# A change to a kernel

A Trainium2 kernel in raw Bass. Each change is traced through the code before it is run; then its result is given, and at the end why.

## The inputs

From the reference program:

~~~python
D_MODEL = 1024
BATCH = 1
SEQ = 256
DEPTH = 1
PLE_DIM = 256
MLA_HEADS = 8
MLA_NOPE_DIM = 64
MLA_ROPE_DIM = 32
MLA_V_DIM = 64
Q_LORA_RANK = 384
KV_LORA_RANK = 256
SB_HEADS = 8
SB_HEAD_DIM = 64
MLA_WIDTH = MLA_HEADS * MLA_V_DIM
SB_WIDTH = SB_HEADS * SB_HEAD_DIM
MIX_WIDTH = MLA_WIDTH + SB_WIDTH
IN_SPLITS = (Q_LORA_RANK,
             Q_LORA_RANK + KV_LORA_RANK,
             Q_LORA_RANK + KV_LORA_RANK + MLA_ROPE_DIM,
             Q_LORA_RANK + KV_LORA_RANK + MLA_ROPE_DIM + SB_WIDTH,
             Q_LORA_RANK + KV_LORA_RANK + MLA_ROPE_DIM + 2 * SB_WIDTH)
IN_COLS = Q_LORA_RANK + KV_LORA_RANK + MLA_ROPE_DIM + 3 * SB_WIDTH
ROPE_THETA = 10000.0
Q_BLOCK = 128
N_EXPERTS = 32
TOP_K = 4
D_FF = 1024
SWIGLU_LIMIT = 7.0
SWIGLU_ALPHA = 1.702
EXPERT_BLOCK = 128
RMS_EPS = 1e-6
MAX_POS_OFFSET = 4096
N_ATTN_HEADS = 8
HEAD_DIM = 64
D_ATTN = N_ATTN_HEADS * HEAD_DIM
MOBA_BLOCK = 256
MOBA_TOPK = 3
Q_CHUNK = 16
N_BUCKETS = 32
MAX_DISTANCE = 128
def setup_inputs(seed=0):
    out = dict(first_inputs(seed))
    for name, value in second_inputs(seed + 1).items():
        if name != "x":
            out[name + "_2"] = value
    return out
def setup_inputs(seed=0):
    import zlib
    import numpy as np
    out = dict(_drawn_inputs(seed))
    spreads = {}
    factors = {'b_gu': 8.0,
     'b_dn': 8.0,
     'g_ple': 6.768,
     'b_r_2': 23.438,
     'b_i_2': 8.0,
     'b_conv_ffn_2': 3.468}
    for name, (base, spread) in spreads.items():
        noise = np.random.default_rng([zlib.crc32(name.encode()), seed]).standard_normal(out[name].shape)
        drawn = base * np.exp(spread * noise) if base else spread * noise
        out[name] = __import__('jax').numpy.asarray(drawn.astype(out[name].dtype))
    for name, factor in factors.items():
        out[name] = (out[name] * factor).astype(out[name].dtype)
    return out
~~~

## The kernel

This version passes the check below. Parts that the changes do not touch are left out, as marked.

~~~python
import math
from contextlib import ExitStack
import numpy as np
import concourse.bass as bass
from concourse import mybir
F32 = mybir.dt.float32
F32R = mybir.dt.float32r
I32 = mybir.dt.int32
U32 = mybir.dt.uint32
ALU = mybir.AluOpType
ACT = mybir.ActivationFunctionType
AX = mybir.AxisListType
P = 128
T = 256
D = 1024
KD = D // P
NE = 32
# ... lines 18 to 50 left out
        self.sem, self.base, n = sem, {}, 0
# ... lines 52 to 59 left out
        self.sem, self.n = sem, 0
# ... lines 61 to 65 left out
class Banks:
    def __init__(self, full, out):
        self.full, self.out = full, out
        self.uses, self.next = [0] * 8, 0
    def take(self, b=None):
        if b is None:
            b = self.next
            self.next = (b + 1) % 8
        self.uses[b] += 1
        return b, self.uses[b] - 1
# ... lines 76 to 81 left out
    def emptied(self, use):
        return self.out[use[0]], use[1] + 1
def build_program(nc, I, out):
    ctx = ExitStack()
    with ctx:
        def sb(name, shape, dt=F32):
            return ctx.enter_context(nc.sbuf_tensor(name, shape, dt))
        def sem(name):
            return ctx.enter_context(nc.semaphore(name))
# ... lines 91 to 99 left out
        ident = sb("ident", [P, P])
# ... lines 101 to 106 left out
        ps = ctx.enter_context(nc.psum_tensor("ps", [P, 8, 512], F32))
# ... lines 108 to 116 left out
        def halves(buf):
# ... lines 118 to 155 left out
        yhi, ylo = ([Xf[:, 2048 + 1024 * j + 512 * i:2560 + 1024 * j + 512 * i] for i in range(2)] for j in range(2))
        S = [x.bitcast(F32) for x in Sr]
        junk_m = ar(2048, 1024)
        uhi, ulo = (Wf[:, 2048 * i:2048 * i + 2048].rearrange("p (t d) -> p t d", t=2) for i in range(2))
        GTr = [Wf[:, 4096 + 512 * i:4608 + 512 * i].rearrange("p (e t) -> p e t", e=2) for i in range(2)]
# ... lines 161 to 172 left out
        gT, gs, bdn = ar(10848, T), ar(11104, NE), ar(11136, D)
# ... lines 174 to 181 left out
        B0, B1 = halves(Bb)
        wbd = [ar(3072 + 512 * i, 4, P) for i in range(2)]
        S2 = ar(4096, 3072)
        T0, T1 = halves(S2)
# ... lines 186 to 197 left out
        rows, used = {}, [0, 0, 0, 0]
# ... lines 199 to 204 left out
        def stage_row(tile, name, src, n):
            rows[name] = (tile, used[tile])
# ... lines 207 to 217 left out
        n_staged = [sum(t == tile for t, _, _ in staged) for tile in range(4)]
        def col(name, k=0):
            tile, r = rows[name]
# ... lines 221 to 225 left out
        for i, v in enumerate([ring[:, 2 * j:2 * j + 2, :].rearrange("p a n -> p (a n)") for j in range(4)] + [ar(12288, 4096), ar(16384, 4096)]):
# ... lines 227 to 233 left out
        def load(src, n_cols, place=None, **shape):
            i = place
            if place is None:
# ... lines 237 to 245 left out
        def slot(n, a=None):
            v = places[loads[n][2]]
            return v if a is None else v[:, 0:a[0] * a[1]].rearrange("p (a b) -> p a b", a=a[0])
# ... lines 249 to 307 left out
        order = {n: s for s, n in enumerate(SPL)}
        s_land = [sem(f"s_land{i}") for i in range(len(places))]
        BK = Banks([sem(f"s_full{b}") for b in range(8)], [sem(f"s_out{b}") for b in range(8)])
        full, taken = BK.full, BK.out
# ... lines 312 to 318 left out
        s_scat = sem("s_scattered")
        act_own, dve_own = sem("s_act_own"), sem("s_dve_own")
        pool = Events(sem("s_pool"), zero=1, ident=1, mzero=2, msk=3, iota=1, one=1, tri=2, i32=1, ez=1, eoh=2, wz=1)
# ... lines 322 to 342 left out
        s_gate, s_gp, s_scale, s_uhi, s_ulo = sem("s_gates"), sem("d_gp"), sem("s_moe_scale"), sem("s_rows_hi"), sem("s_rows_lo")
        s_mk, s_sel, s_wg = sem("s_mask"), sem("s_sel"), sem("s_router_weights")
        s_uT = [sem("s_uT_dve"), sem("s_uT_act")]
        s_m1 = sem("s_most")
        s_used = sem("s_ring_used")
        s_glu, s_lin, s_sig, s_actv = sem("s_glu"), sem("s_lin"), sem("s_sig"), sem("s_actv")
# ... lines 349 to 354 stand in the diff
        s_sigm, s_hple = sem("s_ple_gate"), sem("s_h_scaled")
        s_xc, s_log_a = sem("s_conv"), sem("s_log_a")
        s_ri, s_decay, s_tanh, s_root2, s_gelu = (sem("s_" + n) for n in ("r_i", "decay", "tanh", "root", "gelu"))
        s_var = sem("s_one_minus")
        lru = Events(sem("s_lru_pool"), ix=1, av2=1, it=1)
        s_xfree, s_r0, s_u0 = sem("s_x_free"), sem("s_ffn_root0"), sem("s_ffn_rows0")
# ... lines 361 to 363 left out
        take, takes = BK.take, BK.takes
        U_c3 = take()
        U_xT = takes(4)
        U_qk = takes(2)
        U_q0 = (U_qk[0], take(0))
        U_rs = take()
        U_qk += takes(2)
        U_c = takes(3)
        U_a = [[take(5), None], [None, None]]
        U_z0, U_z1 = [take(6), take(7)], [[take(0), take(1)], [take(2), take(3)]]
        U_a[0][1], U_a[1] = take(4), [take(6), take(7)]
        U_rb = take(3)
        U_v = [take(0), take(1)]
        U_cT = [take(b) for b in (2, 4, 5)]
        U_uq = [[take(3), take(6)], [take(7), take(2)]]
        U_ukv = [[take(5), take(4)], [take(0), take(1)]]
        U_hq, U_hk = [take(b) for b in (3, 6, 7, 2)], [take(b) for b in (5, 4, 0, 1)]
        BK.next = 5
# ... lines 382 to 387 left out
        U_o = [takes(2) for _ in range(2)]
        U_mT = takes(2)
        U_uT = [takes(2) for _ in range(2)]
        U_l = takes(2)
        U_pos = takes(2)
        GB, LB, DB, TB = 4, 5, 6, 7
        U_gath = {(0, i): take(i) for i in range(4)}
        U_up, U_dn, U_turn, U_pT, U_gs = {}, {}, {}, {}, {}
        U_y, used_at = None, {}
# ... lines 397 to 403 stand in the diff
                plan_place(x // 2)
            if x == 1:
                U_turn[0] = take(TB)
            if x in (2, 3):
                U_gath[1, 2 * x - 4] = take(TB)
            if x == BDN:
                U_gT = take(TB)
            U_up[x] = (take(0), take(1)) if x == 1 else (take(GB), take(LB))
# ... lines 412 to 417 left out
            for j in range(4):
                n_used += j < 3
                for n, _, _ in L_dn[x - 1][2 * j:2 * j + 2]:
                    used_at[n] = (s_used, n_used) if j < 3 else BK.filled(U_dn[x - 1])
            if x == 1:
                U_y = [[take(0), take(1)], [take(2), take(3)]]
            if x == MOST:
                U_most = take(TB)
            if x in (2, 3):
                U_gath[1, 2 * x - 3] = take(TB)
            if 4 <= x < NE - 4:
                U_gath[x // 4 + 1, x % 4] = take(TB)
            U_turn[x] = take(TB)
            if x == EMB - 1:
                U_pp0 = take(TB)
            if x == EMB:
                U_pp = [[take(TB) for _ in range(2)] for _ in range(2)]
        plan_down(NE - 1)
        for j in range(4):
            n_used += j < 3
            for n, _, _ in L_dn[NE - 1][2 * j:2 * j + 2]:
                used_at[n] = (s_used, n_used) if j < 3 else BK.filled(U_dn[NE - 1])
        BK.next = 4
        U_hT = takes(4)
        U_pg = [[None, None], [None, None]]
        for n in range(2):
            for t in range(2):
                U_pg[t][n] = take()
# ... lines 446 to 450 left out
        U_rsb = take()
        U_q2 += takes(3)
        U_gr = takes(4)
        U_t0, U_t1 = takes(2), [takes(2) for _ in range(2)]
# ... lines 455 to 458 left out
        U_mix = [takes(2) for _ in range(2)]
        U_aT = takes(2)
        U_fT = [takes(2) for _ in range(2)]
        U_cv = takes(44)
        U_dd = [takes(2) for _ in range(2)]
# ... lines 464 to 479 left out
        pair_free[15] = BK.filled(U_y[1][1])
# ... lines 481 to 494 left out
        def whole(use, n=512):
# ... lines 496 to 502 left out
        def h_moe(t, n):
            return BK.emptied(U_y[t][n])
# ... lines 505 to 507 left out
        def _(e):
# ... lines 509 to 512 left out
            for n, (dst, src, i, before, _) in enumerate(loads):
                if n == L_gu[OVX + 1][0]:
                    e.wait_ge(s_over, 1)
                    most = e.value_load(over, min_val=0, max_val=T)
                    with e.If(most >= CAP + 1):
                        e.wait_ge(*BK.filled(U_dn[OVX - 1]))
# ... lines 519 to 548 left out
            for t in range(2):
                for n in range(2):
                    c = slice(n * 512, (n + 1) * 512)
# ... lines 552 to 556 left out
        def _(e):
            e.memset(ident[:, :], 0.0).then_inc(pool.sem, 1)
            e.wait_ge(*pool["zero", 0])
            e.affine_select(out=ident[:, :], in_=ident[:, :], compare_op=ALU.not_equal, fill=1.0, base=0,
# ... lines 561 to 564 left out
            for m, (op, fill) in enumerate(((ALU.is_ge, NEG), (ALU.is_gt, NEG), (ALU.is_gt, 0.0))):
# ... lines 566 to 612 left out
            for n, q in enumerate((32, 96)):
                b = bgu2[q:q + 32]
                e.tensor_tensor(b, braw[q:q + 32], b.bitcast(F32), ALU.subtract).then_inc(s_blo, 1)
# ... lines 616 to 624 left out
            e.wait_ge(*BK.filled(U_dn[NE - 1]))
# ... lines 626 to 657 left out
        def _(e):
# ... lines 659 to 663 left out
            def split(s):
# ... lines 665 to 668 left out
                e.activation(halved(s)[0], loads[n][0], ACT.Copy).then_inc(s_hi, 1)
            def first_split(half):
                k = slice(4 * half, 4 * half + 4)
                e.wait_ge(*((s_first, 16) if half == 0 else (s_land[0], 16)))
                e.activation(halved(0)[0][:, k], loads[0][0][:, k], ACT.Copy).then_inc((s_hi0, s_hi)[half], 1)
# ... lines 674 to 684 left out
            def half_mean(name, t):
                e.wait_ge(*squares[name, 2 * t])
                e.activation(halfc[:, t:t + 1], ss[:, 2 * t:2 * t + 1], ACT.Identity, scale=1.0 / D,
# ... lines 688 to 703 left out
            def q_columns(i):
                e.wait_ge(*BK.filled(U_qk[i]))
                e.activation(qsT[:, 2 * i:2 * i + 2, :], in_two(U_qk[i]), ACT.Copy).then_inc(taken[U_qk[i][0]], 1)
            for m, x in enumerate(U_q0):
                e.wait_ge(*BK.filled(x))
                e.activation(qsT[:, m, :], whole(x, T), ACT.Copy).then_inc(taken[x[0]], 1)
# ... lines 710 to 732 left out
            for t in range(2):
                e.wait_ge(*BK.filled(U_a[t][0]))
                e.activation(prow[:, t, 0:384], whole(U_a[t][0], 384), ACT.Copy,
                             scale=r0[:, t:t + 1]).then_inc(taken[U_a[t][0][0]], 1)
# ... lines 737 to 748 left out
            e.activation(R8, ps[0:8, U_rb[0], :], ACT.Copy).then_inc(taken[U_rb[0]], 1)
# ... lines 750 to 754 left out
            e.activation(halved(10)[0][:, 0], loads[SPL[10]][0][:, 0], ACT.Copy).then_inc(s_hi10, 1)
            e.activation(halved(10)[0][:, 1], loads[SPL[10]][0][:, 1], ACT.Copy).then_inc(s_hi, 1)
            split(11)
            for t in range(2):
                e.wait_ge(*BK.filled(U_v[t]))
                e.activation(vs[:, t, :], whole(U_v[t]), ACT.Copy, scale=r0[:, t:t + 1]).then_inc(taken[U_v[t][0]], 1)
            e.wait_ge(sticks, 1)
            e.activation(L[:, 0:1024], L[:, 0:1024], ACT.Exp).then_inc(weights, 1)
            for t in range(2):
                for c in range(2):
                    e.wait_ge(*BK.filled(U_uq[t][c]))
                    e.wait_ge(*normed["c", 0])
                    e.activation(qrow[:, t, c * 384:(c + 1) * 384], whole(U_uq[t][c], 384), ACT.Copy,
                                 scale=rs[:, t:t + 1]).then_inc(taken[U_uq[t][c][0]], 1)
            split(12)
            for t in range(2):
                for c in range(2):
                    e.wait_ge(s_kh, 2 * t + c + 1)
                    src = ps[:, U_ukv[t][c][0], :].rearrange("p (h d) -> p h d", h=4)
                    e.activation(vh[:, t, 4 * c:4 * c + 4, :], src[:, :, 64:128], ACT.Copy,
                                 scale=rs[:, 2 + t:3 + t]).then_inc(taken[U_ukv[t][c][0]], 1)
            for dst, uses, banks in ((qT, U_hq, (1, 3)), (kT, U_hk, range(4))):
                for i in banks:
                    e.wait_ge(*BK.filled(uses[i]))
                    e.activation(dst[0:96, 2 * i:2 * i + 2, :], in_two(uses[i])[0:96],
                                 ACT.Copy).then_inc(taken[uses[i][0]], 1)
# ... lines 781 to 783 left out
            def weights_in(g):
                x = U_wl[g]
                e.wait_ge(*BK.filled(x))
                e.activation(Z[:, g * 512:(g + 1) * 512], whole(x), ACT.Copy).then_inc(taken[x[0]], 1)
# ... lines 788 to 797 left out
            for g in (3, 5):
                e.wait_ge(*BK.filled(U_wm[g]))
                e.activation(PT[:, g * 512:(g + 1) * 512], whole(U_wm[g]), ACT.Copy).then_inc(taken[U_wm[g][0]], 1)
# ... lines 801 to 813 left out
            e.activation(bgu2, braw, ACT.Copy).then_inc(s_bhi, 1)
# ... lines 815 to 818 left out
            e.activation(uTp[:, 0, :], whole(U_uT[0][0]), ACT.Copy).then_inc(taken[U_uT[0][0][0]], 1)
            def rows_hi(t, c):
                e.wait_ge(s_scale, t + 1)
                e.wait_ge(*pair14)
                e.activation(uhi[:, t, c].rearrange("q (i p) -> q i p", i=4), by_rows(h[:, t, c]), ACT.Copy,
                             scale=rs[:, t:t + 1]).then_inc(s_uhi, 1)
# ... lines 825 to 827 left out
            e.activation(halfc[:, 1:2], ss[:, 1:2], ACT.Identity, scale=1.0 / D, bias=epsc).then_inc(s_half.sem, 1)
            rows_hi(0, slice(0, 512))
            e.wait_ge(*BK.filled(U_uT[1][0]))
            e.activation(uTp[:, 2, :], whole(U_uT[1][0]), ACT.Copy).then_inc(taken[U_uT[1][0][0]], 1)
# ... lines 832 to 835 left out
            rows_hi(1, slice(0, 512))
            rows_hi(0, slice(512, 1024))
            rows_hi(1, slice(512, 1024))
            prime(ACT.Exp)
            def gather(j, i):
# ... lines 841 to 844 left out
                for a in range(2):
                    y = e.activation(xg[j % 2][:, 2 * i + a, :], ps[:, x[0], a * 256:(a + 1) * 256], ACT.Copy,
                                     scale=gp[:, 2 * i + a:2 * i + a + 1])
                y.then_inc(taken[x[0]], 1)
            def turn(x):
                if x >= 2:
                    e.wait_ge(*BK.filled(U_dn[x - 2]))
                e.wait_ge(*BK.filled(U_turn[x]))
                e.activation(actT[x % 2], ps[:, TB, :].rearrange("p (j m) -> p j m", j=4),
                             ACT.Copy).then_inc(taken[TB], 1)
            def gates(x):
                e.wait_ge(s_glu, x + 1)
                e.activation(sig, glu, ACT.Sigmoid, scale=1.702).then_inc(s_sig, 1)
            def place(i):
                e.wait_ge(*BK.filled(U_pT[i]))
                if i >= 2:
                    e.wait_ge(s_scat, 2 * i - 2)
                e.activation(GTr[i % 2], in_two(U_pT[i]), ACT.Copy).then_inc(taken[TB], 1)
            def down(x):
                e.wait_ge(*BK.filled(U_dn[x]))
# ... lines 865 to 871 stand in the diff
                    with e.Fori(0, MORE * NE) as r:
                        e.wait_ge(o_p, r * 6 + 1)
                        for k in range(KD):
                            e.activation(xo[:, k, :], ps[:, GB, k * CAP:(k + 1) * CAP], ACT.Copy,
                                         scale=gp[:, k:k + 1]).then_inc(o_a, 1)
                        e.wait_ge(o_p, r * 6 + 2)
                        e.activation(GTo, ps[:, DB, 0:T], ACT.Copy).then_inc(o_a, 1)
                        e.wait_ge(o_v, r * 14 + 11)
                        e.activation(sig, glu, ACT.Sigmoid, scale=1.702).then_inc(o_a, 1)
                        e.wait_ge(o_p, r * 6 + 4)
                        e.activation(actT[0], ps[:, TB, :].rearrange("p (j m) -> p j m", j=4), ACT.Copy).then_inc(o_a, 1)
                        e.wait_ge(o_p, r * 6 + 5)
                        e.activation(yb[0], ps[:, DB, :], ACT.Copy).then_inc(o_a, 1)
# ... lines 885 to 889 left out
            gates(0)
            for x in range(1, NE):
                if x == 1 or x % 2 == 0:
                    place(x // 2)
                if x == 1:
                    turn(0)
# ... lines 896 to 907 stand in the diff
                    e.wait_ge(*own.now())
                    e.activation(lam0, lam0, ACT.Exp, scale=-1.0).then_inc(own.sem, own.up())
                    e.wait_ge(*own.now())
                    e.activation(lam0, lam0, ACT.Ln, bias=1.0).then_inc(s_lam, 1)
                if x == MOST:
                    e.wait_ge(s_over, 1)
                    most = e.value_load(over, min_val=0, max_val=T)
                if x == EMB - 1:
                    e.wait_ge(*BK.filled(U_pp0))
                    e.activation(pT, in_two(U_pp0), ACT.Copy).then_inc(taken[TB], 1)
                if x == EMB:
                    for t in range(2):
                        for n in range(2):
                            e.wait_ge(*BK.filled(U_pp[t][n]))
                            e.activation(pp[:, t, n * 512:(n + 1) * 512], ps[:, TB, :], ACT.Copy).then_inc(taken[TB], 1)
                if x == OVX:
                    more_rounds()
            down(NE - 1)
            split(16)
            for c in range(2):
                x = U_y[1][c]
                e.wait_ge(*BK.filled(x))
                e.activation(h[:, 1, c * 512:(c + 1) * 512], whole(x), ACT.Copy).then_inc(taken[x[0]], 1)
            parts("ple", U_hT, xin[0], KD, lambda k: col("g_ple", k))
# ... lines 932 to 939 left out
            def gate_half(n):
                for t in range(2):
                    e.wait_ge(*BK.filled(U_pg[t][n]))
                    e.activation(u[:, t, n * 512:(n + 1) * 512], whole(U_pg[t][n]), ACT.Sigmoid,
                                 scale=rs[:, t:t + 1]).then_inc(taken[U_pg[t][n][0]], 1)
# ... lines 945 to 965 left out
            for t in range(2):
                e.activation(h[:, t, :], u[:, t, :], ACT.Copy, scale=rs[:, 2 + t:3 + t]).then_inc(s_hple, 1)
            for i in range(2):
                split(24 + i)
                e.wait_ge(*BK.filled(U_q2[i]))
                e.activation(q2[:, 2 * i:2 * i + 2, :], in_two(U_q2[i]), ACT.Copy).then_inc(taken[U_q2[i][0]], 1)
            split(26)
            for g, (dst, bias) in enumerate(((rg, "b_r_2"), (ig, "b_i_2"))):
# ... lines 974 to 983 left out
            e.activation(tv, rg, ACT.Tanh, scale=-1.0).then_inc(s_tanh, 1)
# ... lines 985 to 1001 left out
            for t in range(2):
                e.wait_ge(*BK.filled(U_v2[t]))
                e.activation(v2[:, t, :], whole(U_v2[t]), ACT.Copy, scale=rs[:, t:t + 1]).then_inc(taken[U_v2[t][0]], 1)
# ... lines 1005 to 1007 left out
            for c in range(4):
                e.wait_ge(s_lru, c + 1)
                e.activation(X[:, 0, 4 + c, :], xr[:, c, :], ACT.Copy).then_inc(x_hi.sem, 1)
            split(31)
            split(32)
            for k in (0, 2):
                e.wait_ge(*BK.filled(U_aT[k // 2]))
                e.activation(X[:, 0, k:k + 2, :], in_two(U_aT[k // 2]), ACT.Copy).then_inc(x_hi.sem, 1)
# ... lines 1016 to 1036 left out
            e.activation(u[:, 0, :], h[:, 0, :], ACT.Copy, scale=rs[:, 2:3]).then_inc(s_u0, 1)
            square_h(1)
            root(1, 3, D, squares["ffn", 1], ss[:, 1:2])
            for t in range(2):
                for i in range(2):
                    x = U_fT[t][i]
                    e.wait_ge(*BK.filled(x))
                    for j in range(4):
                        k = 4 * i + j
                        y = e.activation(X[:, 0, k, t * P:(t + 1) * P], ps[:, x[0], j * P:(j + 1) * P], ACT.Copy,
                                         scale=col("g_pre_ffn_2", k))
# ... lines 1048 to 1050 left out
            def inner(k):
# ... lines 1052 to 1058 left out
                e.activation(X[:, 0, k % 8, :], fT[:, k, :], ACT.Copy).then_inc(s_fhi, 1)
            for i in range(11):
                for half in range(2):
                    for m in range(2):
# ... lines 1063 to 1073 left out
                        e.activation(tmp[y], ps[:, x[0], 0:T], ACT.Identity, scale=col("w_conv_ffn_2b", c),
# ... lines 1075 to 1089 left out
        def _(e):
# ... lines 1091 to 1093 left out
            def split(s):
                hi, lo = halved(s)
                e.wait_ge(s_hi, s + 1)
                e.tensor_tensor(lo, loads[SPL[s]][0], hi.bitcast(F32), ALU.subtract).then_inc(s_lo, 1)
            def first_split(half):
# ... lines 1099 to 1101 left out
                e.tensor_tensor(lo[:, k], loads[0][0][:, k], hi[:, k].bitcast(F32),
                                ALU.subtract).then_inc((s_lo0, s_lo)[half], 1)
# ... lines 1104 to 1129 left out
            e.wait_ge(*pool["ident", 0])
# ... lines 1131 to 1246 left out
            e.tensor_tensor(lo[:, 0], loads[SPL[10]][0][:, 0], hi[:, 0].bitcast(F32), ALU.subtract).then_inc(s_lo10, 1)
            e.wait_ge(s_hi, 11)
            e.tensor_tensor(lo[:, 1], loads[SPL[10]][0][:, 1], hi[:, 1].bitcast(F32), ALU.subtract).then_inc(s_lo, 1)
# ... lines 1250 to 1276 left out
            for j, x in enumerate(U_m0):
# ... lines 1278 to 1283 left out
            for j, x in enumerate(U_m1):
# ... lines 1285 to 1288 left out
            for t, (st, uses) in enumerate(((S0, U_m0), (S1, U_m1))):
# ... lines 1290 to 1322 left out
            g0 = col0[0] + rows["g_moe"][1]
# ... lines 1324 to 1345 left out
            def rows_lo(t, c, n, blocks=slice(0, 4)):
                in_fours = lambda x: x.rearrange("q (i p) -> q i p", i=4)[:, blocks]
                e.wait_ge(s_uhi, n)
                e.scalar_tensor_tensor(out=in_fours(ulo[:, t, c]), in0=by_rows(h[:, t, c])[:, blocks], scalar=rs[:, t:t + 1],
                                       in1=in_fours(uhi[:, t, c].bitcast(F32)), op0=ALU.mult, op1=ALU.subtract).then_inc(s_ulo, 1)
# ... lines 1351 to 1356 left out
            rows_lo(0, slice(0, 512), 1)
# ... lines 1358 to 1387 left out
            rows_lo(1, slice(0, 512), 2, slice(0, 2))
            select_first(1)
            rows_lo(1, slice(0, 512), 2, slice(2, 4))
            def gates_in():
                e.tensor_tensor(e8, v8[:, :, 0:4], bc(v8[:, :, 0:1], [P, 2, 4]), ALU.subtract).then_inc(s_topd, 1)
# ... lines 1393 to 1402 left out
            def select(j):
                c = slice(4 * j, 4 * j + 4)
# ... lines 1405 to 1408 left out
            def gates(x):
# ... lines 1410 to 1421 left out
                if x:
                    e.wait_ge(*BK.filled(U_turn[x - 1]))
                e.tensor_tensor(actv.rearrange("q (i p) -> q i p", i=4), by_rows(lin), by_rows(sig), ALU.mult).then_inc(s_actv, 1)
            def rows_of(i):
                c = slice(2 * (i % 2), 2 * (i % 2) + 2)
# ... lines 1427 to 1429 left out
                    e.wait_ge(s_sel, i // 2 + 2)
                for t in range(2):
                    x = e.tensor_copy(Sg[:, t], bc(S[i // 2 % 2][:, t, c, :].unsqueeze(2), [P, 2, 2, CAP]))
                x.then_inc(s_Sg, 1)
            def gates_of(i):
# ... lines 1435 to 1443 stand in the diff
                    e.wait_ge(s_gate, 1)
                    e.memset(bgo, 0.0).then_inc(s_set, 1)
                    for r in range(MORE):
                        c = slice(r * NE, (r + 1) * NE)
                        e.tensor_scalar(tb[:, :, c], posm, -float(CAP * (r + 1)), None, ALU.add).then_inc(s_set, 1)
                        e.tensor_copy(gt[:, :, c], gate).then_inc(s_set, 1)
                    e.wait_ge(s_set, 1 + 2 * MORE)
                    with e.Fori(0, MORE * NE) as r:
# ... lines 1452 to 1458 left out
                        for i, x in enumerate((tb, gt)):
# ... lines 1460 to 1464 left out
                        e.tensor_scalar(glu, ps[:, GB, :], 7.0, None, ALU.min).then_inc(o_v, 1)
# ... lines 1466 to 1473 left out
            rows_lo(0, slice(512, 1024), 3)
            rows_lo(1, slice(512, 1024), 4)
# ... lines 1476 to 1479 left out
            for x in range(1, NE):
# ... lines 1481 to 1488 left out
                down(x - 1)
# ... lines 1490 to 1501 left out
                if x == 2:
                    lam = cols[:, col0[0] + rows["lam_2"][1]:col0[0] + rows["lam_2"][1] + 4]
# ... lines 1504 to 1509 left out
                    gm, gf = (cols[:, col0[0] + rows[g][1]:col0[0] + rows[g][1] + 8] for g in ("g_pre_mix_2", "g_final"))
                    step(e.tensor_tensor(gm, gm, gf, ALU.mult))
            down(NE - 1)
            for c in range(2):
                x = U_y[0][c]
# ... lines 1515 to 1517 left out
            parts("ple", U_hT, *xin, KD, lambda k: col("g_ple", k))
# ... lines 1519 to 1522 left out
            def gate_half(n):
                c = slice(n * 512, (n + 1) * 512)
# ... lines 1525 to 1551 left out
            step(e.tensor_scalar(dg[:, 0, :], ident[:, :], rs[:, 0:1], None, ALU.mult))
            e.tensor_scalar(dg[:, 1, :], ident[:, :], rs[:, 1:2], None, ALU.mult).then_inc(normed.sem, 1)
            split(23)
            def scaled(dst, i, use, done):
                e.wait_ge(*BK.filled(use))
                e.tensor_tensor(dst[:, 2 * i:2 * i + 2, :], in_two(use), bc(rsb.unsqueeze(1), [P, 2, T]),
                                ALU.mult).then_inc(done, 1)
# ... lines 1559 to 1642 left out
            for c in range(4):
                e.wait_ge(*x_hi["lru", c])
                e.tensor_tensor(X[:, 1, 4 + c, :], xr[:, c, :], X[:, 0, 4 + c, :].bitcast(F32),
                                ALU.subtract).then_inc(s_lrul, 1)
# ... lines 1647 to 1655 left out
            for k in (0, 2):
                x = U_aT[k // 2]
                e.wait_ge(*x_hi["aT", k // 2])
                e.tensor_tensor(X[:, 1, k:k + 2, :], in_two(x), X[:, 0, k:k + 2, :].bitcast(F32),
                                ALU.subtract).then_inc(taken[x[0]], 1)
# ... lines 1661 to 1690 left out
            e.tensor_tensor(lo[:, 4:8], loads[SPL[34]][0][:, 4:8], hi[:, 4:8].bitcast(F32), ALU.subtract).then_inc(s_lo, 1)
# ... lines 1692 to 1703 left out
            def inner(k):
                e.wait_ge(s_fhi, k + 1)
                e.tensor_tensor(X[:, 1, k % 8, :], fT[:, k, :], X[:, 0, k % 8, :].bitcast(F32),
                                ALU.subtract).then_inc(s_flo, 1)
# ... lines 1708 to 1742 left out
        def _(e):
            def claim(use):
                if use[1]:
                    e.wait_ge(*BK.out_before(use))
# ... lines 1747 to 1759 left out
            def rows_in(s, ks, kk0, uses, x, k_first, k_last, width, n_cols, x_ready=None, by_tile=False, w_ready=None):
# ... lines 1761 to 1763 left out
                turns = [(i, k, t, (n,)) for t in range(2) for n in ns for i, k in enumerate(ks)] if by_tile else [
# ... lines 1765 to 1843 left out
            e.wait_ge(*pool["ident", 0])
# ... lines 1845 to 1856 left out
            e.transpose(whole(U_c3, 8), stage[0:8, 3, :], ident[0:8, 0:8]).then_inc(full[U_c3[0]], 1)
# ... lines 1858 to 1897 left out
            for tile in range(3):
# ... lines 1899 to 1901 left out
                e.transpose(whole(U_c[tile], n), stage[0:n, tile, :], ident[0:n, 0:n]).then_inc(full[U_c[tile][0]], 1)
# ... lines 1903 to 2001 left out
            def weigh_columns(s0, s1, order_, uses, ready):
# ... lines 2003 to 2005 left out
                for g, x in enumerate(uses):
                    claim(x)
                    for j in range(4):
                        c, src = blocks[4 * g + j]
                        e.wait_ge(*ready(c))
                        y = e.transpose(ps[:, x[0], j * P:(j + 1) * P], src, ident[:, :])
# ... lines 2012 to 2054 left out
            def turned_rows(t, half):
# ... lines 2056 to 2058 left out
                for q in range(4):
                    k = 4 * half + q
                    y = e.transpose(ps[:, x[0], q * P:(q + 1) * P], h[:, t, k * P:(k + 1) * P], ident[:, :])
# ... lines 2062 to 2066 left out
            def bias(x):
                e.wait_ge(s_Ex, x + 1)
                for half, use in enumerate(U_up[x]):
# ... lines 2070 to 2080 left out
            def kept_busy(use, n):
                claim(use)
                for _ in range(n):
                    e.transpose(ps[:, use[0], 0:P], ident[:, :], ident[:, :])
# ... lines 2085 to 2101 left out
            kept_busy(U_gath[0, 3], 5)
            e.wait_ge(s_mk, 2)
            e.matmul(whole(U_pos[1], NE), tri, mk[:, 1, :], start=False, stop=True).then_inc(full[U_pos[1][0]], 1)
            kept_busy(U_gath[0, 3], 11)
            def gather(j, i):
# ... lines 2107 to 2112 left out
                for a in range(2):
                    k = 2 * i + a
                    for t in range(2):
# ... lines 2116 to 2118 left out
                        for part in (uhi, ulo):
                            y = e.matmul(ps[:, x[0], a * 256:(a + 1) * 256], part[:, t, k * P:(k + 1) * P], Sr[j % 2][:, t],
                                         start=part is uhi and t == 0, stop=part is ulo and t == 1)
                y.then_inc(full[x[0]], 1)
            def up(x):
# ... lines 2124 to 2128 left out
                for k in range(KD):
# ... lines 2130 to 2139 left out
                    if x == BDN and k == 4:
                        claim(U_gT)
                        for t in range(2):
                            y = e.transpose(ps[0:NE, TB, t * P:(t + 1) * P], gate[:, t, :], ident[:, :])
# ... lines 2144 to 2149 left out
                    for half, use in enumerate(U_up[x]):
# ... lines 2151 to 2157 left out
            def turn(x):
                claim(U_turn[x])
                e.wait_ge(s_actv, x + 1)
                for j in range(4):
                    y = e.transpose(ps[:, TB, j * P:(j + 1) * P], actv[:, j * P:(j + 1) * P], ident[:, :])
                y.then_inc(full[TB], 1)
            def place(i):
                claim(U_pT[i])
                e.wait_ge(s_Sg, i + 1)
                for j in range(2):
                    for t in range(2):
                        y = e.transpose(ps[:, TB, j * T + t * P:j * T + (t + 1) * P], Sg[:, t, j].rearrange("p c s -> p (c s)"),
                                        ident[:, :])
                y.then_inc(full[TB], 1)
                claim(U_gs[i])
                e.wait_ge(s_gate, 1)
                for j in range(2):
                    for t in range(2):
# ... lines 2176 to 2213 stand in the diff
                    e.wait_ge(s_set, 1 + 2 * MORE)
                    with e.Fori(0, MORE * NE) as r:
                        e.wait_ge(o_v, r * 14 + 10)
                        for k in range(KD):
                            for part in (uhi, ulo):
                                for t in range(2):
                                    y = e.matmul(ps[:, GB, k * CAP:(k + 1) * CAP], part[:, t, k * P:(k + 1) * P].bitcast(F32),
                                                 So[:, t, :], start=part is uhi and t == 0, stop=part is ulo and t == 1)
                        y.then_inc(o_p, 1)
                        for t in range(2):
                            y = e.transpose(ps[:, DB, t * P:(t + 1) * P], Sgo[:, t, :], ident[:, :])
# ... lines 2225 to 2227 left out
                        for half, bank in ((0, GB), (1, LB)):
                            for c in range(2):
                                w0 = half * D + c * 512
                                e.matmul(ps[c * 64:c * 64 + 64, bank, :], bc(ident[:, 0:1], [P, CAP]), bgo[:, w0:w0 + 512], start=True,
# ... lines 2232 to 2237 left out
                        for j in range(4):
                            y = e.transpose(ps[:, TB, j * P:(j + 1) * P], actv[:, j * P:(j + 1) * P], ident[:, :])
# ... lines 2240 to 2242 left out
                        for c in range(2):
                            for kk in range(KD):
                                y = e.matmul(ps[c * 64:c * 64 + 64, DB, :], actT[0][:, kk % 4, (kk // 4) * 64:(kk // 4) * 64 + 64],
                                             wdn_o[:, kk // 4, kk % 4, c * 512:(c + 1) * 512], start=kk == 0, stop=kk == KD - 1)
                        y.then_inc(o_p, 1)
                        e.wait_ge(o_a, r * 12 + 12)
                        for t in range(2):
                            for c in range(2):
                                y = e.matmul(ps[:, U_y[t][c][0], :], GTo[c * 64:c * 64 + 64, t * P:(t + 1) * P],
# ... lines 2252 to 2256 left out
            for x in range(1, NE):
# ... lines 2258 to 2260 left out
                down(x - 1)
                if x == MOST:
                    claim(U_most)
                    e.wait_ge(s_m1, 1)
                    e.transpose(ps[0:1, TB, 0:P], m1, ident[:, :]).then_inc(full[TB], 1)
                if x in (2, 3):
                    gather(1, 2 * x - 3)
# ... lines 2268 to 2274 stand in the diff
                if x == BDN:
                    e.wait_ge(*BK.emptied(U_gT))
                    e.wait_ge(s_bdn, 16)
                    for t in range(2):
                        for c in range(2):
                            e.matmul(ps[:, U_y[t][c][0], :], gT[0:NE, t * P:(t + 1) * P], bdn[0:NE, c * 512:(c + 1) * 512],
                                     start=False, stop=False)
                if x == HIN:
                    for t in range(2):
                        for c in range(2):
                            e.matmul(ps[:, U_y[t][c][0], :], ident[:, :], h[:, t, c * 512:(c + 1) * 512], start=False, stop=False)
                if x == EMB - 1:
                    claim(U_pp0)
                    e.wait_ge(s_p, 16)
                    for k in range(2):
                        for t in range(2):
                            y = e.transpose(ps[:, TB, k * T + t * P:k * T + (t + 1) * P], prow2[:, t, k * P:(k + 1) * P],
                                            ident[:, :])
                    y.then_inc(full[TB], 1)
                if x == EMB:
# ... lines 2295 to 2297 left out
                    for t in range(2):
                        for n in range(2):
                            claim(U_pp[t][n])
                            for k in range(2):
                                y = e.matmul(ps[:, TB, :], pT[:, k, t * P:(t + 1) * P], w[:, k, n * 512:(n + 1) * 512],
                                             start=k == 0, stop=k == 1)
# ... lines 2304 to 2311 stand in the diff
                turned(U_hT[i], h, 2 * i, 2)
            hT_ready = lambda k: BK.emptied(U_hT[k // 2])
            pg0, pg1 = ([[U_pg[t][n]] for t in range(2)] for n in range(2))
            rows_first(16, range(0, 4), [U_pg[t][0] for t in range(2)], lambda k: x_hi["ple", k // 2], hT_ready, s_pair)
            rows_in(17, range(4, 8), 0, pg0, xin, 0, 7, 512, 512, hT_ready)
            rows_in(18, range(0, 4), 0, pg1, xin, 0, 7, 512, 512).then_inc(s_pair, 1)
# ... lines 2318 to 2361 left out
            for i in range(2):
                claim(U_aT[i])
                for j in range(2):
                    for t in range(2):
                        e.wait_ge(*BK.emptied(U_o2[t]))
                        k = 2 * i + j
                        y = e.transpose(ps[:, U_aT[i][0], j * T + t * P:j * T + (t + 1) * P], o2[:, t, k * P:(k + 1) * P],
                                        ident[:, :])
# ... lines 2370 to 2373 left out
            def kept_busy(use, n):
                claim(use)
                for _ in range(n):
                    e.transpose(ps[:, use[0], 0:P], ident[:, :], ident[:, :])
            for t in range(2):
                kept_busy(U_fT[t][0], (32, 9)[t])
# ... lines 2380 to 2383 left out
                for i in range(2):
                    x = U_fT[t][i]
                    claim(x)
                    for j in range(4):
                        y = e.transpose(ps[:, x[0], j * P:(j + 1) * P], u[:, t, (4 * i + j) * P:(4 * i + j + 1) * P], ident[:, :])
# ... lines 2389 to 2391 left out
            kept_busy(U_cv[0], 6)
# ... lines 2393 to 2406 left out
            turns = [(k, t, (0, 1)) for k in range(20) for t in range(2)] + [
                (k, t, (n,)) for t in range(2) for n in range(2) for k in (20, 21)]
            for k, t, ns in turns:
# ... lines 2410 to 2414 left out
                for n in ns:
                    x = U_dd[t][n]
                    c = slice(n * 512, (n + 1) * 512)
# ... lines 2418 to 2445 left out
~~~

## The check

Each version is built for the chip and then run in the instruction-level simulator with its race detector on. The run must end, and the outputs must be finite and agree with the reference within bounds. A version can fail by a data race, a semaphore race, a deadlock, NaN or inf, wrong values, a read of memory that it has not written, or a refusal by the build. The simulator fills memory that was never written with NaN and refuses most reads of bytes that still belong to an earlier tile.

## Change 1, to the kernel above

~~~diff
--- before.py
+++ after.py
@@ -349,6 +349,7 @@
         s_Sg = sem("s_sg")
         s_Ex = sem("s_one_hot")
         s_bhi, s_blo, s_yhi = sem("s_bias_hi"), sem("s_bias_lo"), sem("s_y_hi")
+        s_ylo0 = sem("s_last_y_lo_first_half")
         s_lam = sem("s_lam_log")
         s_set, s_end = sem("s_set"), sem("s_end")
         o_p, o_a, o_v, o_d = (sem(f"s_o{n}") for n in "pavd")
@@ -397,7 +398,7 @@
         def plan_place(i):
             U_pT[i], U_gs[i] = take(TB), take(DB)
         def plan_down(x):
-            U_dn[x] = take(DB)
+            U_dn[x] = take(DB if x < NE - 1 else GB)
         n_used = 0
         for x in range(NE):
             if x == 1 or x and x % 2 == 0:
@@ -865,7 +866,8 @@
                 if x >= 2:
                     e.wait_ge(s_scat, x - 1)
                 e.wait_ge(*BK.emptied(U_gs[x // 2]))
-                e.activation(yhi[x % 2], ps[:, DB, :], ACT.Copy, scale=gs[:, x:x + 1]).then_inc(s_yhi, 1)
+                for c in [slice(0, 512)] if x < NE - 1 else [slice(0, 256), slice(256, 512)]:
+                    e.activation(yhi[x % 2][:, c], ps[:, U_dn[x][0], c], ACT.Copy, scale=gs[:, x:x + 1]).then_inc(s_yhi, 1)
             def more_rounds():
                 with e.If(most >= CAP + 1):
                     e.wait_ge(s_set, 1 + 2 * MORE)
@@ -896,12 +898,15 @@
                 if x in (2, 3):
                     gather(1, 2 * x - 4)
                 gates(x)
-                down(x - 1)
+                if x < NE - 1:
+                    down(x - 1)
                 if x in (2, 3):
                     gather(1, 2 * x - 3)
                 if 4 <= x < NE - 4:
                     gather(x // 4 + 1, x % 4)
                 turn(x)
+                if x == NE - 1:
+                    down(x - 1)
                 if x == 2:
                     lam = cols[:, col0[0] + rows["lam_2"][1]:col0[0] + rows["lam_2"][1] + 4]
                     e.activation(lam0, lam, ACT.Abs).then_inc(own.sem, own.up())
@@ -1435,9 +1440,12 @@
                 e.wait_ge(*BK.filled(U_gs[i]))
                 e.tensor_copy(gs[:, 2 * i:2 * i + 2], ps[:, DB, 0:2]).then_inc(taken[DB], 1)
             def down(x):
-                e.wait_ge(s_yhi, x + 1)
-                e.scalar_tensor_tensor(out=ylo[x % 2], in0=ps[:, DB, :], scalar=gs[:, x:x + 1], in1=yhi[x % 2].bitcast(F32), op0=ALU.mult,
-                                       op1=ALU.subtract).then_inc(taken[DB], 1)
+                b = U_dn[x][0]
+                halves = [(slice(0, 512), taken[b])] if x < NE - 1 else [(slice(0, 256), s_ylo0), (slice(256, 512), taken[b])]
+                for i, (c, done) in enumerate(halves):
+                    e.wait_ge(s_yhi, x + i + 1)
+                    e.scalar_tensor_tensor(out=ylo[x % 2][:, c], in0=ps[:, b, c], scalar=gs[:, x:x + 1],
+                                           in1=yhi[x % 2][:, c].bitcast(F32), op0=ALU.mult, op1=ALU.subtract).then_inc(done, 1)
             def more_rounds():
                 with e.If(most >= CAP + 1):
                     e.wait_ge(*BK.filled(U_dn[OVX - 1]))
@@ -2176,38 +2184,49 @@
                         y = e.matmul(ps[:, DB, j:j + 1], Sg[:, t, j].rearrange("p c s -> p (c s)"),
                                      gate[:, t, 2 * i + j:2 * i + j + 1], start=t == 0, stop=t == 1)
                 y.then_inc(full[DB], 1)
-            def down(x):
-                claim(U_dn[x])
-                e.wait_ge(*BK.emptied(U_turn[x]))
-                for kk in range(KD):
+            def down(x, rows=range(KD)):
+                b = U_dn[x][0]
+                if rows[0] == 0:
+                    claim(U_dn[x])
+                    e.wait_ge(*BK.emptied(U_turn[x]))
+                for kk in rows:
                     n, i, m = L_dn[x][kk]
                     w = slot(n, (m, D))[:, i]
                     if i == 0:
                         e.wait_ge(s_land[loads[n][2]], 16 * loads[n][4])
                     a = actT[x % 2][:, kk % 4, (kk // 4) * 64:(kk // 4) * 64 + 64]
                     for c in range(2):
-                        y = e.matmul(ps[c * 64:c * 64 + 64, DB, :], a, w[:, c * 512:(c + 1) * 512], start=kk == 0,
+                        y = e.matmul(ps[c * 64:c * 64 + 64, b, :], a, w[:, c * 512:(c + 1) * 512], start=kk == 0,
                                      stop=kk == KD - 1)
                     if kk == KD - 1:
-                        y.then_inc(full[DB], 1)
+                        y.then_inc(full[b], 1)
                     elif kk % 2:
                         y.then_inc(s_used, 1)
             def scatter(x):
                 e.wait_ge(*BK.emptied(U_dn[x]))
                 e.wait_ge(*BK.emptied(U_pT[x // 2]))
-                turns = [(t, c) for t in range(2) for c in range(2)] if x < NE - 1 else [(t, c) for c in range(2) for t in range(2)]
-                for t, c in turns:
+                for t, c in [(t, c) for t in range(2) for c in range(2)]:
                     b, q = U_y[t][c][0], slice(c * 64, c * 64 + 64)
                     if x == 0:
                         claim(U_y[t][c])
                     for part in (yhi, ylo):
                         y = e.matmul(ps[:, b, :], GTr[x // 2 % 2][q, x % 2, t * P:(t + 1) * P], part[x % 2][q, :],
-                                     start=x == 0 and part is yhi,
-                                     stop=x == NE - 1 and part is ylo)
-                    if x == NE - 1:
-                        y.then_inc(full[b], 1)
-                if x < NE - 1:
-                    y.then_inc(s_scat, 1)
+                                     start=x == 0 and part is yhi, stop=False)
+                y.then_inc(s_scat, 1)
+            def scatter_last():
+                x = NE - 1
+                for c in range(2):
+                    q = slice(c * 64, c * 64 + 64)
+                    for half in range(2):
+                        e.wait_ge(*((s_ylo0, 1) if half == 0 else BK.emptied(U_dn[x])))
+                        m = slice(half * 256, half * 256 + 256)
+                        for t in range(2):
+                            b = U_y[t][c][0]
+                            for part in (yhi, ylo):
+                                y = e.matmul(ps[:, b, m], GTr[x // 2 % 2][q, x % 2, t * P:(t + 1) * P], part[x % 2][q, m],
+                                             start=False, stop=half == 1 and part is ylo)
+                            if half:
+                                y.then_inc(full[b], 1)
             def more_rounds():
                 with e.If(most >= CAP + 1):
                     e.wait_ge(*BK.emptied(U_turn[OVX]))
@@ -2268,7 +2287,8 @@
                 if 4 <= x < NE - 4:
                     gather(x // 4 + 1, x % 4)
                 turn(x)
-                scatter(x - 1)
+                if x < NE - 1:
+                    scatter(x - 1)
                 if x == MOST:
                     e.wait_ge(s_over, 1)
                     most = e.value_load(over, min_val=0, max_val=T)
@@ -2304,8 +2324,16 @@
                             y.then_inc(full[TB], 1)
                 if x == OVX:
                     more_rounds()
-            down(NE - 1)
-            scatter(NE - 1)
+            down(NE - 1, range(0, 4))
+            scatter(NE - 2)
+            down(NE - 1, range(4, KD))
+            def kept_busy(use, n):
+                claim(use)
+                for _ in range(n):
+                    e.transpose(ps[:, use[0], 0:P], ident[:, :], ident[:, :])
+            kept_busy(U_hT[1], 7)
+            scatter_last()
+            kept_busy(U_hT[1], 6)
             for i in range(4):
                 for t in range(2):
                     e.wait_ge(*h_moe(t, i // 2))
~~~

### Trace

1. The hunks, in order.
- New semaphore `s_ylo0`.
- `plan_down`: `U_dn[31]` takes bank GB (4) instead of DB (6).
- ScalarE `down`: reads bank `U_dn[x][0]`; for x=31 two halves of 256 columns, two increments of `s_yhi`.
- ScalarE loop: at x=31 `down(30)` moves behind `turn(31)`.
- VectorE `down`: for x=31 two halves; the first increments `s_ylo0`, the second `taken[4]`.
- TensorE `down` gains `rows`; `scatter` never stops a group and always increments `s_scat`; new `scatter_last` in halves, incrementing `full[b]` of banks 0 to 3.
- TensorE loop: `scatter(30)` leaves trip x=31.
- TensorE tail: `down(31, 0..3)`, `scatter(30)`, `down(31, 4..7)`, `kept_busy(U_hT[1], 7)`, `scatter_last()`, `kept_busy(U_hT[1], 6)`.

2. Bank 4 bookkeeping. At x=31 `U_up[31] = (take(GB), take(LB))`; after the loop `plan_down(NE - 1)` takes bank 4 as the next use, and `U_hT = takes(4)` with `BK.next = 4` gives banks 4, 5, 6, 7. Each use needs one increment of `full` and one of `taken`. For `U_dn[31]`, `y.then_inc(full[b], 1)` fires at kk=7 only, and `taken[4]` fires on the second VectorE half only. `claim(U_dn[31])` runs once because `rows[0] == 0` holds only for the first call. It waits for the emptying of `U_up[31][0]`; the line of VectorE `gates` that gives it is left out. Bank 6 loses one use, so `U_hT[2]` follows `U_dn[30]`, emptied by VectorE `down(30)`. The counts agree.

3. Counts of `s_yhi`, `s_used`, `s_scat`. ScalarE `down(0..30)` brings `s_yhi` to 31; `down(31)` gives 32 and 33. VectorE waits `x + i + 1`: x=0 waits 1, x=15 waits 16, x=31 waits 32 for i=0 and 33 for i=1. `s_used` rises at kk=1, 3 in the first call and kk=5 in the second, three in order, as the planner's `n_used += j < 3` expects. `s_scat` still reaches 31 with `scatter(30)`; the largest printed waits are `s_scat >= 30` in `down(31)` and `2*15-2 = 28` in `place(15)`. All are met.

4. Can the new order close a cycle? TensorE trip 31 runs `up(31)`, `down(30)`, `turn(31)`, with `scatter(29)` done in trip 30. `turn(31)` needs `s_actv >= 32`, from VectorE `gates(31)`, which needs ScalarE `gates(31)`; that precedes the moved `down(30)`. In the printed VectorE loop `down(x - 1)` sits at line 1489, and the call of `gates(x)` is left out. If `gates(31)` came after `down(30)` there, VectorE would wait `s_yhi >= 31`, which ScalarE now gives only after `turn(31)`, which needs `s_actv >= 32`: a cycle. The ScalarE loop printed has gates before down, and eight lines precede `down(x - 1)` on VectorE, but the placing is not printed and no finding rests on it. In the tail, `down(31, 0..3)` waits `emptied(U_turn[31])`, given by ScalarE `turn(31)`; `scatter(30)` waits `emptied(U_dn[30])`, given after ScalarE `down(30)` and VectorE `down(30)`, neither of which needs later TensorE work. ScalarE `down(31)` waits `filled(U_dn[31])`, given by the second call. No printed cycle.

5. Split group in bank 4. `start=kk == 0` is issued for c=0 on partitions 0 to 63 and c=1 on 64 to 127. The Trainium skill, PSUM — Partial Sum Buffer, states that a starting matmul clears the written bits of its bank on the quadrants it writes only. `scatter(30)` between the calls writes banks 0 to 3 with `start=False`, so bank 4 keeps its bits and kk=4..7 add. `scatter_last` also has `start=False` and adds into columns whose bits were set by `scatter(0)`. `stop` falls once per bank, at half 1, part `ylo`.

6. SBUF buffers. `yhi[1]`, `ylo[1]` were last read by `scatter(29)`; ScalarE `down(31)` waits `s_scat >= 30`, which that scatter gives, and VectorE follows through `s_yhi`. `yhi[0]`, written by the delayed `down(30)`, waits `s_scat >= 29`. `scatter_last` with c=0, half 0 waits `s_ylo0 >= 1`, which follows `s_yhi >= 32`, so columns 0 to 255 of both parts are written; half 1 waits `emptied(U_dn[31])`, which follows 33. It drops the wait on `emptied(U_pT[15])`, but `scatter(30)` made that wait earlier on the same queue, for the same `GTr[1]`. Operands `part[1][q, m]` are 64 by 256 and start on the same partition as `GTr[...][q]`.

7. `kept_busy(U_hT[1], ...)`. `U_hT[1]` is bank 5; `claim` waits for the emptying of `U_up[31][1]`, the last reader. The transposes write `ps[:, 5, 0:128]` without incrementing `full[5]`, and nobody reads bank 5 until `filled(U_hT[1])`. A start there clears bits of bank 5 only. The name `kept_busy` is redefined inside the same function after its two earlier printed calls have run, with the same body.

8. The halves in bank 4, ScalarE against VectorE. Before the change ScalarE read the whole of DB, incremented `s_yhi`, and only then VectorE read it. Now ScalarE issues two activations back to back: `ps[:, 4, 0:256]` giving 32, then `ps[:, 4, 256:512]` giving 33. VectorE's first half waits `s_yhi >= 32` and reads `in0=ps[:, 4, 0:256]`. Does anything keep it apart from ScalarE's second activation? ScalarE has no wait on `s_ylo0` between its halves, and VectorE does not wait 33 until i=1. Both read bank 4 on all 128 partitions, so all four quadrants, and they start at about the same moment. The Trainium skill, PSUM — Partial Sum Buffer, states that two engines on the same bank and quadrant at once raise a collision error, reads against reads and disjoint columns included, and that guarding goes by bank, not address. The pair is unordered on every schedule.

9. Is the same pair already in the passing code, ordered differently? For `U_ukv`, ScalarE waits `s_kh` before reading its columns 64 to 128 of the bank, and for `U_aT` VectorE waits `x_hi["aT", k // 2]` after ScalarE's read. The printed passing code serialises the two engines per bank; the new halves are the printed place that does not. One doubt remains: a detector that tracks bytes would find two reads of disjoint columns harmless, and the Trainium skill does not say how the simulator treats this.

10. Weighing. Counts, bank uses, written bits and SBUF orderings close on printed lines. The cycle of step 4 depends on an unprinted call and is not counted. The overlap in step 8, ScalarE reading `ps[:, 4, 256:512]` while VectorE reads `ps[:, 4, 0:256]` after `s_yhi >= 32`, has no ordering line at all, and a PSUM bank conflict counts as a data race. The forecast is a failure by that conflict in the last expert's `down`, with a pass the next most likely outcome.

Verdict before the run: it fails with a data race (chance of passing: 35 in 100).

### Result

The version failed with a data race.

~~~text
PsumBankConflict: PSUM bank conflict (core 0): DVE READ(ps) and the earlier Activation READ(ps) both use PSUM bank 4, partitions 0-31, and nothing orders them: the earlier instruction is Activation instruction #312 and engine DVE is only synchronized with Activation instructions through #311.
Prior Instruction I-1611 : ACT Activation out=[dt.float32r@X_set+2816:[[4096, 128], [1, 256]]] in=[dt.float32@ps_set+2304:[[4096, 128], [1, 256]], 0, dt.float32@arena_set+11135:[[20480, 128], [1, 1]], 0] func=ActivationFunctionType.Copy  update:S[s_y_hi]++1
Current Instruction I-3215 : DVE TensorScalarPtr wait:S[s_y_hi]>=32 out=[dt.float32r@X_set+3584:[[4096, 128], [1, 256]]] in=[dt.float32@ps_set+2048:[[4096, 128], [1, 256]], dt.float32@arena_set+11135:[[20480, 128], [1, 1]], dt.float32@X_set+2560:[[4096, 128], [1, 256]]] op0=AluOpType.mult reverse0=False op1=AluOpType.subtract reverse1=False apply_transpose=False is_tensor_scalar_addr=False is_scalar_tensor_tensor=True is_tensor_tensor_scan=False negate_second_output=False  update:S[s_last_y_lo_first_half]++1
~~~

## Trying a fix

Step 8 found this. Activation #312 is ScalarE's second half, columns 256 to 511 of bank 4. VectorE's first half waits only `s_y_hi` >= 32, given by #311, so nothing orders the two reads. ScalarE has to wait for `s_ylo0` between its halves.

~~~diff
--- before.py
+++ after.py
@@ -868,4 +868,6 @@
                 e.wait_ge(*BK.emptied(U_gs[x // 2]))
                 for c in [slice(0, 512)] if x < NE - 1 else [slice(0, 256), slice(256, 512)]:
+                    if c.start:
+                        e.wait_ge(s_ylo0, 1)
                     e.activation(yhi[x % 2][:, c], ps[:, U_dn[x][0], c], ACT.Copy, scale=gs[:, x:x + 1]).then_inc(s_yhi, 1)
             def more_rounds():
~~~

The bank 4 readers now alternate: ScalarE half 0, VectorE half 0, ScalarE half 1, VectorE half 1. VectorE's first half needs only `s_yhi` at 32, so the new wait closes no cycle, and no count changes. The halves still reach `scatter_last` separately. What remains is a second fault behind the first, in the tail's `kept_busy` or `scatter_last`; their claims and counts close on the printed lines. Chance of passing: 88 in 100.

The patched version passed the check.

The run confirms that a wait on `s_ylo0` before ScalarE's second half removes the conflict and ends without a cycle; the patched version was not run on a chip. It cures the fault and gives up only the overlap of that activation with VectorE's first half; both halves stay. The forecast's "close on the printed lines" is too strong: the lines that empty `U_up[31]`, on which the claims of banks 4 and 5 wait, are left out.

## Why change 1 failed

The rule is from the Trainium skill, PSUM — Partial Sum Buffer: two engines must not use one bank and quadrant at once, reads against reads and disjoint columns included. Before the change a single activation read the whole bank before its increment of `s_yhi` released VectorE. A chip would be harmed when the reads overlap: the same page reports a collision error and mostly wrong data for colliding readers (not run on a chip).

The trace in hindsight. Step 8 decided it and holds: it names the bank, both column ranges and the wait at 32. Step 9 is loose in one place, since `src[:, :, 64:128]` takes columns 64 to 128 of each of the bank's four 128-column groups, not of the bank as a whole.

The result settles step 9's doubt: the simulator objects by bank and partition range, even for two reads of disjoint columns. The cycle raised in step 4 is absent, since the patched version keeps that order and ends.

Step 10 goes too far in saying that the counts and bank uses close on printed lines. Steps 2 and 7 rested on left-out lines for the emptying of `U_up[31]`, step 4 on the unprinted place of VectorE's `gates(x)`, and step 9 on the unprinted increment of `s_kh`. Step 8's "at about the same moment" was an estimate; the missing order suffices.

To carry over. When a change splits the work on one PSUM bank into pieces among TensorE, ScalarE and VectorE, or any two of them, check that every access of one engine to that bank and quadrant is ordered against every access of the other, by waits in both directions where they alternate, and not only that the columns it needs are ready.
